# Two transformer stacks: masked attention, then gated convolution, attention and routed experts

A Trainium2 kernel in Tile, and a series of changes to it. Each change is traced through the code, then its result is given.

`Weights` streams fp32 weight chunks through four `raw` slots on the sync queue; ScalarE and VectorE split each chunk into float32r `whi` and `wlo` parts. TensorE forms each projection from three matmuls per 128 weight rows that accumulate in a PSUM `acc` tile, which an `evac` function then consumes. `tick`, called between groups of matmuls, writes the next split, runs functions deferred by `later`, and advances the generators at the head of `side` and `bg`, so attention work is interleaved with projections. Each phase has its own SBUF pool, `p1` to `p10`, and the relative-position bias rows go through DRAM tiles `scr`, from which `skew` loads them one element further along per partition. Semaphores come from the framework's record of which instruction reads and writes each tile, and a tile takes its slot at its first write.

## The inputs

The reference program's inputs, by name, type and shape:

~~~text
x: float32 [1, 256, 1024]
rel_bias: float32 [32, 24]
norm_mix: float32 [2, 1024]
norm_ffn: float32 [2, 1024]
a_w_qkv: float32 [1, 1024, 4608]
a_q_gain: float32 [1, 64]
a_k_gain: float32 [1, 64]
a_w_o: float32 [1, 512, 1024]
b_w_qkv: float32 [1, 1024, 3072]
b_q_gain: float32 [1, 64]
b_k_gain: float32 [1, 64]
b_w_o: float32 [1, 1024, 1024]
ffn_w1: float32 [2, 1024, 4096]
ffn_w2: float32 [2, 4096, 1024]
meta_tokens_2: float32 [16, 1024]
emb_ln_g_2: float32 [1024]
emb_ln_b_2: float32 [1024]
rel_bias_2: float32 [32, 8]
w_in_2: float32 [2, 1024, 3840]
conv_dw_2: float32 [2, 31, 512]
conv_b_2: float32 [2, 512]
conv_ln_g_2: float32 [2, 512]
conv_ln_b_2: float32 [2, 512]
sinks_2: float32 [2, 8]
w_attn_proj_2: float32 [2, 512, 1024]
w_conv_proj_2: float32 [2, 512, 1024]
w_out_2: float32 [2, 1024, 1024]
ln1_g_2: float32 [2, 1024]
ln1_b_2: float32 [2, 1024]
ffn_w_gate_2: float32 [1, 1024, 2816]
ffn_w_up_2: float32 [1, 1024, 2816]
ffn_w_down_2: float32 [1, 2816, 1024]
router_2: float32 [1, 1024, 8]
moe_w_gate_2: float32 [1, 8, 1024, 1408]
moe_w_up_2: float32 [1, 8, 1024, 1408]
moe_w_down_2: float32 [1, 8, 1408, 1024]
ln2_g_2: float32 [2, 1024]
ln2_b_2: float32 [2, 1024]
~~~

## The kernel

This version passes the check below. Parts that the changes do not touch are left out, as marked.

~~~python
import math
from contextlib import ExitStack
import numpy as np
import concourse.bass as bass
import concourse.tile as tile
from concourse import mybir
from concourse._compat import with_exitstack
from concourse.masks import make_identity
import concourse._compat as _compat
def _warn_once_fixed(msg, *args, **kwargs):
    kwargs.pop("level", None)
    pass
_compat.warn_once_per_call_stack = _warn_once_fixed
_compat.log.warn_once_per_call_stack = _warn_once_fixed
try:
    import concourse.bass as _b
    _b.log.warn_once_per_call_stack = _warn_once_fixed
except Exception:
    pass
F = mybir.dt.float32
FR = mybir.dt.float32r
BF = mybir.dt.bfloat16
I32 = mybir.dt.int32
U32 = mybir.dt.uint32
AF = mybir.ActivationFunctionType
OP = mybir.AluOpType
AX = mybir.AxisListType
D = 1024
S = 256
M = 16
L = M + S
HD = 64
NEG = -1e30
ALPHA = 4 ** 0.25
KF = 0.703952253
KT = 4
CW = 512
PT = 2
RAWB = 4
HB = 6
VL = 383
def _bucket(d, most):
    n = np.maximum(d, 0)
    nf = np.maximum(n, 1).astype(np.float32)
    large = 16 + (np.log(nf / np.float32(16)) / np.float32(math.log(most / 16))
                  * np.float32(16)).astype(np.int32)
    return np.where(n < 16, n, np.minimum(large, 31))
def distance_tables():
    d = 255 - np.arange(VL)
    def hot(dist, most, ok):
        t = np.zeros((33, len(dist)), np.float32)
        i = np.arange(len(dist))
        t[_bucket(dist, most)[ok], i[ok]] = 1.0
        t[32, ~ok] = 1.0
        return t
    dm = 271 - np.arange(271)
    dd = 15 - np.arange(31)
    return np.concatenate([
        hot(d, 2048, (d >= 0) & (d <= 128)),
        hot(d, 2048, (d >= 0) & (d % 4 == 0)),
        hot(d, 2048, (d >= 0) & (d % 16 == 0)),
        hot(d, 2048, d >= 0),
        hot(d, 128, (d >= 0) & (d < 128)),
        hot(dm, 128, dm >= 0),
        hot(dd, 128, dd >= 0),
    ], axis=1)
class Weights:
    def __init__(self, nc, raws, parts):
        self.nc, self.raws, self.parts = nc, raws, parts
        self.plan, self.raw, self.hl = [], {}, {}
        self.loaded = self.split = self.piece = self.used = self.live = 0
    def add(self, w, rows, c0, cols):
        for c in range(c0, c0 + cols, CW):
            cw = min(CW, c0 + cols - c)
            for k in range(0, rows // 128, KT):
                kt = min(KT, rows // 128 - k)
                self.plan.append((w, k, kt, c, cw))
    def load(self):
        while self.loaded < len(self.plan) and self.loaded < self.split + RAWB:
            w, k, kt, c, cw = self.plan[self.loaded]
            t = self.raws.tile([128, KT, CW], F, name="raw", bufs=RAWB)
            v = w.rearrange("(k p) c -> p k c", p=128)[:, k:k + kt, c:c + cw]
            self.nc.sync.dma_start(t[:, :kt, :cw], v)
            self.raw[self.loaded] = t
            self.loaded += 1
    def step(self):
        i = self.split
        if i >= len(self.plan) or self.live >= HB:
            return False
        nc = self.nc
        _, _, kt, _, cw = self.plan[i]
        self.load()
        k0 = self.piece
        k1 = min(kt, k0 + PT)
        hi = self.parts.tile([128, PT, CW], FR, name="whi", bufs=HB)[:, :k1 - k0, :cw]
        lo = self.parts.tile([128, PT, CW], FR, name="wlo", bufs=HB)[:, :k1 - k0, :cw]
        self.hl.setdefault(i, []).append((hi, lo))
        self.live += 1
        r = self.raw[i][:, k0:k1, :cw]
        nc.scalar.activation(hi, r, AF.Copy)
        nc.vector.tensor_tensor(lo, r, hi.bitcast(F), op=OP.subtract)
        self.piece = k1
        if k1 == kt:
            self.piece = 0
            del self.raw[i]
            self.split += 1
            self.load()
        return True
    def get(self, w, k, c):
        i = self.used
        assert self.plan[i][0] is w and self.plan[i][1] == k and self.plan[i][3] == c, (self.plan[i], k, c)
        while self.split <= i:
            assert self.step()
        kt, cw = self.plan[i][2], self.plan[i][4]
        return kt, cw, [(self.hl[i][j // PT][0][:, j % PT], self.hl[i][j // PT][1][:, j % PT]) for j in range(kt)]
    def done(self):
        self.live -= len(self.hl.pop(self.used))
        self.used += 1
@with_exitstack
def two_stacks_kernel(ctx: ExitStack, tc: tile.TileContext, tables,
# ... lines 121 to 127 left out
    consts = ctx.enter_context(tc.tile_pool(name="consts", bufs=1))
    state = ctx.enter_context(tc.tile_pool(name="state", bufs=1))
    raws = ctx.enter_context(tc.tile_pool(name="raws", bufs=RAWB))
    parts = ctx.enter_context(tc.tile_pool(name="parts", bufs=HB))
    work = ctx.enter_context(tc.tile_pool(name="work", bufs=2))
    psum = ctx.enter_context(tc.tile_pool(name="psum", bufs=1, space=bass.MemoryType.PSUM))
    dram = ctx.enter_context(tc.tile_pool(name="dram", bufs=1, space=bass.MemoryType.DRAM))
    ctx.enter_context(tc.manual_schedule())
    V, A, T, G = nc.vector, nc.scalar, nc.tensor, nc.gpsimd
    W = Weights(nc, raws, parts)
# ... lines 138 to 146 left out
    A_COLS = [c + 512 * g for g in range(3) for c in (0, 1536)] + [3072, 3584, 4096]
    B_COLS = [0, 1024, 2048, 512, 1536, 2560]
# ... lines 149 to 158 left out
    def expert_plan(wt):
        for e in range(8):
            for c in range(0, 1408, CW):
                cw = min(CW, 1408 - c)
                wt.add(mg[e], D, c, cw)
                wt.add(mu[e], D, c, cw)
            wt.add(md[e], 1408, 0, D)
    for l in range(2):
# ... lines 167 to 171 left out
        if l == 0:
            for c in range(0, 2816, CW):
                cw = min(CW, 2816 - c)
                W.add(fg, D, c, cw)
                W.add(fu, D, c, cw)
            W.add(fd, 2816, 0, D)
        else:
            expert_plan(W)
    pend, bg, side = [], [], []
    clock = [0]
    weights = [W]
    def tick(n=1):
        clock[0] += 1
        weights[0].step()
        due = [f for t, f in pend if t <= clock[0]]
        pend[:] = [p for p in pend if p[0] > clock[0]]
        for f in due:
            f()
        for q in [side] + [bg] * n:
            if q and next(q[0], "end") == "end":
                q.pop(0)
    def later(f, n=1):
        pend.append((clock[0] + n, f))
    def drain(n=1):
        while bg or pend or side:
            tick(n)
    def flush():
        while pend:
            tick(0)
    def pipe(n, stages, offs):
        for s in range(n + max(offs)):
            for st, off in zip(stages, offs):
                if 0 <= s - off < n:
                    st(s - off)
            yield
    def wstat(w, rows, c0, cols, X, n, evac, nt=1, fine=0):
        nk = rows // 128
        for c in range(c0, c0 + cols, CW):
            acc = {}
            for k in range(0, nk, KT):
                kt, cw, ws = weights[0].get(w, k, c)
                sub = 1 if (c - c0) // CW < fine else kt
                for j0 in range(0, kt, sub):
                    for m in range(cw // 128):
                        if k + j0 == 0:
                            acc[m] = psum.tile([128, 512], F, name="acc", bufs=4)
                        o = acc[m][:, :n]
                        ms = slice(m * 128, m * 128 + 128)
                        for j in range(j0, j0 + sub):
                            xh, xl = X(k + j)
                            hi, lo = ws[j]
                            T.matmul(o, lhsT=hi[:, ms], rhs=xh, start=(k + j == 0), stop=False)
                            T.matmul(o, lhsT=hi[:, ms], rhs=xl, start=False, stop=False)
                            T.matmul(o, lhsT=lo[:, ms], rhs=xh, start=False, stop=(k + j == nk - 1))
                        if k + j0 + sub == nk:
                            evac((c - c0) // 128 + m, o)
                        if m == cw // 128 - 1 and j0 + sub == kt:
                            weights[0].done()
                        if sub > 1 or m % 4 == 3 or m == cw // 128 - 1:
                            tick(nt)
    def xstat(w, rows, c, X, toks, evac, nt=1):
        acc = {}
        nk = rows // 128
        for k in range(0, nk, KT):
            kt, cw, ws = weights[0].get(w, k, c)
            for tt in range(toks):
                if k == 0:
                    acc[tt] = psum.tile([128, 512], F, name="acc", bufs=4)
                o = acc[tt][:, :cw]
                ts = slice(tt * 128, tt * 128 + 128)
                for j in range(kt):
                    xh, xl = X(k + j)
                    hi, lo = ws[j]
                    T.matmul(o, lhsT=xh[:, ts], rhs=hi, start=(k + j == 0), stop=False)
                    T.matmul(o, lhsT=xh[:, ts], rhs=lo, start=False, stop=False)
                    T.matmul(o, lhsT=xl[:, ts], rhs=hi, start=False, stop=(k + j == nk - 1))
                    if toks == 1 and j == 1 and kt > 2:
                        tick(nt)
                if k + kt == nk:
                    evac(tt, o)
                if tt == toks - 1:
                    weights[0].done()
                tick(nt)
    ident = consts.tile([128, 128], F, name="ident")
    make_identity(nc, ident)
    h = state.tile([128, 8, L], F, name="h")
    pool = ctx.enter_context(ExitStack())
    p1 = pool.enter_context(tc.tile_pool(name="p1", bufs=1))
    xin = p1.tile([128, 2, 1536], F, name="v")[:, :, :D]
    for t in range(2):
        nc.sync.dma_start(xin[:, t], x[0, t * 128:t * 128 + 128])
    pa = p1.tile([128, 512], F, name="zn", bufs=3)[:36, :128]
    A.dma_start(pa[0:16], norm_mix.rearrange("l (k p) -> (l k) p", p=128))
    A.dma_start(pa[16:32], norm_ffn.rearrange("l (k p) -> (l k) p", p=128))
    for i, gn in enumerate((a_q_gain, a_k_gain, b_q_gain, b_k_gain)):
        A.dma_start(pa[32 + i:33 + i].rearrange("o (s d) -> o s d", s=2),
                    bass.AP(tensor=gn.tensor, offset=gn.offset, ap=[[64, 1], [0, 2], [1, 64]]))
    W.load()
    rel1 = consts.tile([33, 24], F, name="rel1")
    G.dma_start(rel1[0:32], rel_bias)
    rel2 = consts.tile([33, 8], F, name="rel2")
# ... lines 273 to 275 left out
    iot = consts.tile([128, 128], F, name="iot")
    G.iota(iot, pattern=[[1, 128]], base=0, channel_multiplier=0, allow_small_or_imprecise_dtypes=True)
    before = consts.tile([128, 128], BF, name="before")
    G.memset(before, 1.0)
    G.affine_select(before, before, pattern=[[1, 128]], compare_op=OP.is_gt, fill=0.0, base=0, channel_multiplier=-1)
    ones = consts.tile([128, 128], BF, name="ones")
    G.memset(ones, 1.0)
    onesd = consts.tile([128, 128], F, name="onesd")
    V.memset(onesd, 1.0 / D)
    onesc = consts.tile([128, 128], F, name="onesc")
    V.memset(onesc, 1.0 / 512)
    par = consts.tile([128, 36], F, name="par")
    for k in range(8):
        p = psum.tile([128, 512], F, name="st", bufs=3)
# ... lines 290 to 292 left out
        if k == 0:
            p = psum.tile([128, 512], F, name="st", bufs=3)
# ... lines 295 to 297 left out
    def bias_tables():
        for i, (r, h0, nh, o, n) in enumerate((
                (rel1, 0, 8, 0, VL), (rel1, 8, 8, VL, VL), (rel1, 16, 8, 2 * VL, VL), (rel1, 0, 16, 3 * VL, VL),
                (rel2, 0, 8, 4 * VL, VL), (rel2, 0, 8, 5 * VL, 271), (rel2, 0, 8, 5 * VL + 271, 31))):
            hot = p1.tile([128, 384], F, name="pT", bufs=5)
            A.dma_start(hot[:33, :n], tables[:, o:o + n])
            yield
            p = psum.tile([128, 512], F, name="st", bufs=3)
            T.matmul(p[:nh, :n], lhsT=r[:, h0:h0 + nh], rhs=hot[:33, :n], start=True, stop=True)
            t = p1.tile([128, 384], F, name="pT", bufs=5)
            A.activation(t[:nh, :n], p[:nh, :n], AF.Copy)
            scr[i] = dram.tile([nh, n], F, name=f"scr{i}")
            G.dma_start(scr[i], t[:nh, :n])
            if i in (0, 1, 2):
                fill_bias(i)
            yield
    def skew(i, h0, nh, off, n, rows=128):
        a = scr[i][:]
        w = a.ap[0][0]
        return bass.AP(tensor=a.tensor, offset=a.offset + h0 * w + off, ap=[[1, rows], [w, nh], [1, n]])
    parb = consts.tile([128, 104 + 248], F, name="parb")
    sinkb = consts.tile([128, 16], F, name="sinkb")
    rth = consts.tile([128, 64], FR, name="rth")
    rtl = consts.tile([128, 64], FR, name="rtl")
    def late_params():
        pb = p1.tile([128, 384], F, name="pT", bufs=5)[:104, :128]
        for i, (a, n) in enumerate(((emb_ln_g, 8), (emb_ln_b, 8), (ln1_g, 16), (ln1_b, 16), (ln2_g, 16), (ln2_b, 16))):
            r0 = (0, 8, 16, 32, 48, 64)[i]
            v = a.rearrange("(k p) -> k p", p=128) if i < 2 else a.rearrange("l (k p) -> (l k) p", p=128)
            G.dma_start(pb[r0:r0 + n], v)
        for i, a in enumerate((conv_b, conv_ln_g, conv_ln_b)):
            G.dma_start(pb[80 + 8 * i:88 + 8 * i], a.rearrange("l (k p) -> (l k) p", p=128))
        dwr = p1.tile([128, 384], F, name="pT", bufs=5)[:124, :256].rearrange("p (l c) -> p l c", l=2)
        for l in range(2):
            G.dma_start(dwr[:, l], conv_dw[l].rearrange("j (k p) -> (j k) p", p=128))
        G.dma_start(sinkb, bass.AP(tensor=sinks.tensor, offset=sinks.offset, ap=[[0, 128], [1, 16]]))
        rt = p1.tile([128, 384], F, name="pT", bufs=5)[:, :64]
        G.dma_start(rt.rearrange("p (k e) -> p k e", k=8), router[0].rearrange("(k p) e -> p k e", p=128))
        yield
        yield
        p = psum.tile([128, 512], F, name="st", bufs=3)
        T.transpose(p[:, :104], pb, ident[:104, :104])
        for l in range(2):
            T.transpose(p[:, 104 + 124 * l:228 + 124 * l], dwr[:, l], ident[:124, :124])
        V.tensor_copy(parb, p[:, :352])
        yield
        split_into(rth, rtl, rt)
        yield
        mt = [p1.tile([128, 384], F, name="pT", bufs=5)[:M, :256] for _ in range(4)]
        for i in range(4):
            G.dma_start(mt[i], meta_tokens[:, 256 * i:256 * i + 256])
        yield
        yield
        p = psum.tile([128, 512], F, name="st", bufs=3)
        for k in range(8):
            T.transpose(p[:, k * M:k * M + M], mt[k // 2][:, k % 2 * 128:k % 2 * 128 + 128], ident[:M, :M])
        V.tensor_copy(h[:, :, 0:M], p[:, :8 * M].rearrange("p (k t) -> p k t", k=8))
        yield
    def temp(n):
        return work.tile([128, L], F, name="tmp", bufs=6)[:, :n]
    def split_into(hi, lo, src):
        A.activation(hi, src, AF.Copy)
        V.tensor_tensor(lo, src, hi.bitcast(F), op=OP.subtract)
    def rsqrt(xt, y, a):
        V.tensor_scalar(y.bitcast(I32), xt.bitcast(I32), -0.5, float(0x5f1ffff9), op0=OP.mult, op1=OP.add)
        s, c = -1.0, 2.38924456
        for i in range(3):
            V.tensor_tensor(a, y, y, op=OP.mult)
            V.scalar_tensor_tensor(a, a, s, xt, op0=OP.mult, op1=OP.mult)
            V.scalar_tensor_tensor(y, a, c, y, op0=OP.add, op1=OP.mult)
            s, c = -0.5 * KF * KF, 1.5
    def falling(a):
        d = [list(i) for i in a.ap]
        st, n = d[-1]
        return bass.AP(tensor=a.tensor, offset=a.offset + st * (n - 1), ap=d[:-1] + [[-st, n]])
    flip = [0]
    def copy_out(o, i):
        flip[0] ^= 1
        if flip[0]:
            A.activation(o, i, AF.Copy)
        else:
            V.tensor_copy(o, i)
    def new_x():
        return (state.tile([128, 8, L + 2], FR, name="xhi"), state.tile([128, 8, L + 2], FR, name="xlo"))
    def sel_x(xt, a, b):
        return lambda k: (xt[0][:, k, a:b], xt[1][:, k, a:b])
    class Rms:
        def __init__(self, g0):
            self.g0 = g0
            self.x = new_x()
            self.sum = state.tile([128, L], F, name="sum2")[:, :S]
        def add(self, k):
            g = par[:, self.g0 + k:self.g0 + k + 1]
            hk = h[:, k, M:]
            hi, lo = self.x[0][:, k, M:L], self.x[1][:, k, M:L]
            A.activation(hi, hk, AF.Copy, scale=g)
            V.scalar_tensor_tensor(lo, hk, g, hi.bitcast(F), op0=OP.mult, op1=OP.subtract)
            if k == 0:
                A.activation(self.sum, hk, AF.Square)
            else:
                sq = temp(S)
                A.activation(sq, hk, AF.Square)
                V.tensor_tensor(self.sum, self.sum, sq, op=OP.add)
        def end(self):
            p = psum.tile([128, 512], F, name="st", bufs=3)
            T.matmul(p[:, :S], lhsT=onesd, rhs=self.sum, start=True, stop=True)
            self.ms = state.tile([128, L], F, name="sum1")[:, :S]
            V.tensor_scalar(self.ms, p[:, :S], 1e-6, None, op0=OP.add)
        def token_major(self):
            p = psum.tile([128, 512], F, name="st", bufs=3)
            for t in range(2):
                T.transpose(p[:, t * 128:t * 128 + 128], self.ms[:, t * 128:t * 128 + 128], ident)
            xt = work.tile([128, 2], F, name="msxt", bufs=1)
            V.tensor_copy(xt, p.rearrange("p (t c) -> p t c", c=128)[:, 0:2, 0])
            self.e = work.tile([128, 2], F, name="mse", bufs=1)
            V.tensor_scalar(self.e, xt, 1e-6, None, op0=OP.mult)
            y = work.tile([128, 2], F, name="msy", bufs=1)
            rsqrt(xt, y, work.tile([128, 2], F, name="msa", bufs=1))
            self.r = work.tile([128, 2], F, name="msr", bufs=1)
            V.tensor_scalar(self.r, y, KF, None, op0=OP.mult)
        def squared(self):
            y = temp(S)
            rsqrt(self.ms, y, temp(S))
            self.r2 = state.tile([128, L], F, name="mean")[:, :S]
            V.scalar_tensor_tensor(self.r2, y, KF * KF, y, op0=OP.mult, op1=OP.mult)
    class Norm:
        def __init__(self, beta, c0, g0, b0):
            self.beta, self.c0, self.n, self.g0, self.b0 = beta, c0, L - c0, g0, b0
            self.x = new_x()
            for j, p0 in ((L, g0), (L + 1, b0)):
                split_into(self.x[0][:, :, j], self.x[1][:, :, j], parb[:, p0:p0 + 8])
            self.s1 = state.tile([128, L], F, name="sum1")[:, :self.n]
            self.s2 = state.tile([128, L], F, name="sum2")[:, :self.n]
            self.ready = 0
        def col(self, p0, k):
            return parb[:, p0 + k:p0 + k + 1]
        def hk(self, k):
            return h[:, k, self.c0:]
# ... lines 436 to 445 left out
        def shift(self):
# ... lines 447 to 452 left out
            p = psum.tile([128, 512], F, name="st", bufs=3)
# ... lines 454 to 463 left out
        def add(self, k):
            hk = self.hk(k)
            hi, lo = self.x[0][:, k, self.c0:L], self.x[1][:, k, self.c0:L]
            g = self.col(self.g0, k)
            A.activation(hi, hk, AF.Copy, scale=g)
            V.scalar_tensor_tensor(lo, hk, g, hi.bitcast(F), op0=OP.mult, op1=OP.subtract)
            if k == 0:
                A.activation(self.s2, hk, AF.Square)
            else:
                sq = temp(self.n)
                A.activation(sq, hk, AF.Square)
                V.tensor_tensor(self.s1, h[:, 0, self.c0:] if k == 1 else self.s1, hk, op=OP.add)
                V.tensor_tensor(self.s2, self.s2, sq, op=OP.add)
        def end(self):
            n = self.n
            p = psum.tile([128, 512], F, name="st", bufs=3)
            T.matmul(p[:, :n], lhsT=onesd, rhs=self.s1, start=True, stop=True)
            q = psum.tile([128, 512], F, name="st", bufs=3)
            T.matmul(q[:, :n], lhsT=onesd, rhs=self.s2, start=True, stop=True)
            self.mean = state.tile([128, L], F, name="mean")[:, :n]
            self.y = state.tile([128, L], F, name="rstd")[:, :n]
# ... lines 485 to 490 left out
        def fix(self, acc, n, p=128):
            c = work.tile([128, 2], F, name="fixc", bufs=4)[:p]
            A.activation(c, acc[:p, n:n + 2], AF.Copy)
            t = temp(n)[:p]
            V.scalar_tensor_tensor(t, self.mean[:p], c[:, 0:1], acc[:p, :n], op0=OP.mult, op1=OP.subtract)
            V.scalar_tensor_tensor(t, t, -KF, self.y[:p], op0=OP.mult, op1=OP.mult)
            return t, c[:, 1:2]
# ... lines 498 to 509 left out
    def head_scores(qT, kT, i, Lb, mx):
        hp = slice(64 * (i % 2), 64 * (i % 2) + 64)
        j = i // 2
        p = psum.tile([128, 512], F, name="st", bufs=3)
        T.matmul(p[:, 0:128], lhsT=qT[hp, j, 0:128], rhs=kT[hp, j, 0:128], start=True, stop=True)
        T.matmul(p[:, 128:384], lhsT=qT[hp, j, 128:256], rhs=kT[hp, j, 0:256], start=True, stop=True)
        V.tensor_tensor_reduce(Lb[:, 0:128], p[:, 0:128], Lb[:, 0:128], 1.0, -3.0e38, OP.add, OP.max, mx[0])
        V.tensor_tensor_reduce(Lb[:, 128:384], p[:, 128:384], Lb[:, 128:384], 1.0, -3.0e38, OP.add, OP.max, mx[1])
    def softmax_head(P3, mx, den):
        nm = work.tile([128, 2], F, name="nm", bufs=2)
        V.tensor_reduce(nm, mx, AX.X, OP.max, negate=True)
        for t, c in ((0, slice(0, 128)), (1, slice(128, 384))):
            A.activation(P3[:, :, c], P3[:, :, c], AF.Exp, bias=nm[:, t:t + 1], accum_out=den[:, t:t + 1])
        rd = work.tile([128, 2], F, name="rd", bufs=2)
# ... lines 524 to 526 left out
    def head_pv(o, vc, pts, v, half):
        rows = slice(64 * half, 64 * half + 64)
        n = len(pts)
        for g in range(n):
            T.matmul(o[rows, 0:256], lhsT=v[:, 0, vc[g]:vc[g] + 64], rhs=pts[g][:, 0:256], start=(g == 0), stop=False,
                     skip_group_check=True)
            T.matmul(o[rows, 128:256], lhsT=v[:, 1, vc[g]:vc[g] + 64], rhs=pts[g][:, 256:384], start=False,
                     stop=(g == n - 1), skip_group_check=True)
    lgs = {}
    def fill_bias(i):
        if i < 3:
            G.dma_start(lgs[0][:, :, i, 0:128], skew(i, 0, 8, 128, 128))
            G.dma_start(lgs[0][:, :, i, 128:384], skew(i, 0, 8, 0, 256))
        else:
            A.dma_start(lgs[1][:, :, 0, 0:128], skew(3, 0, 16, 128, 128))
            A.dma_start(lgs[1][:, :, 0, 128:384], skew(3, 0, 16, 0, 256))
    def first_layer(l, rms, pool):
        nG, nH = (3, 8) if l == 0 else (1, 16)
        nv = 512 * nG if l == 0 else 1024
        o_kt = 4 if l == 0 else 8
        Lg = pool.tile([128, nH, nG, 384], F, name="Lg")
        lgs[l] = Lg
        v = pool.tile([128, 2, nv], F, name="v")
        Ohi = pool.tile([128, o_kt, S], FR, name="Ohi")
        Olo = pool.tile([128, o_kt, S], FR, name="Olo")
        if l == 0:
            side.append(bias_tables())
            side.append(late_params())
        else:
            fill_bias(3)
        later(rms.end)
        later(rms.token_major, 2)
        Xf = sel_x(rms.x, M, L)
        mx = pool.tile([128, nH, 2, nG], F, name="mx")
        den = pool.tile([128, nH, 2], F, name="den")
        pts, ob = {}, {}
        def qk(dst, gain, scale, turned=lambda a: a):
            gs = work.tile([128, 1], F, name="gs", bufs=2)
            V.tensor_scalar(gs, par[:, gain:gain + 1], scale * KF, None, op0=OP.mult)
            ss = work.tile([128, 2, 8], F, name="ss", bufs=2)
            accs = []
            def evac(tt, acc):
                accs.append(acc)
                sq = pool.tile([128, 512], F, name="zn", bufs=3)
                A.activation(sq, acc, AF.Square)
# ... lines 572 to 576 left out
                y = work.tile([128, 2, 8], F, name="qy", bufs=2)
                rsqrt(ss, y, work.tile([128, 2, 8], F, name="qa", bufs=1))
                for t in range(2):
                    zn = pool.tile([128, 512], F, name="zn", bufs=3)
# ... lines 581 to 584 left out
            def turn(tt, zn):
                p = psum.tile([128, 512], F, name="st", bufs=3)
                for i in range(4):
                    T.transpose(p[:, i * 128:i * 128 + 128], zn[:, i * 128:i * 128 + 128], ident)
                A.activation(turned(dst[:, :, tt * 128:tt * 128 + 128]), p.rearrange("p (i t) -> p i t", i=4),
                             AF.Copy, scale=gs)
            return evac
        def vv(c):
            def evac(tt, acc):
                A.activation(v[:, tt, c:c + 512], acc, AF.Copy, scale=rms.r[:, tt:tt + 1])
            return evac
        def scores(g, q, k, h0):
            def f(i):
                hh = h0 + i
                head_scores(q, k, i, Lg[:, hh, g, :], [mx[:, hh, t, g:g + 1] for t in range(2)])
            return f
        def soft(h0):
            def f(i):
                softmax_head(Lg[:, h0 + i], mx[:, h0 + i], den[:, h0 + i])
            return f
        def turn(h0):
            def f(i):
                pts[h0 + i] = []
                for g in range(nG):
                    p = psum.tile([128, 512], F, name="st", bufs=3)
                    for b in range(3):
                        T.transpose(p[:, b * 128:b * 128 + 128], Lg[:, h0 + i, g, b * 128:b * 128 + 128], ident)
                    t = pool.tile([128, 384], F, name="pT", bufs=5)
# ... lines 613 to 615 left out
        def pv(h0):
            def f(i):
                hh = h0 + i
                if hh % 2 == 0:
                    ob[0] = psum.tile([128, 512], F, name="o", bufs=1)
# ... lines 621 to 625 left out
        def qk_tiles():
            return [pool.tile([128, 4, S], F, name="qk", bufs=4) for _ in range(2)]
# ... lines 628 to 649 left out
        def add_h(m, acc):
            V.tensor_tensor(h[:, m, M:], h[:, m, M:], acc, op=OP.add)
            nrm.add(m)
        wstat(wo[l], 128 * o_kt, 0, D, lambda k: (Ohi[:, k], Olo[:, k]), S, add_h, fine=1)
        return nrm
    def first_ffn(l, nrm, nxt, pool):
        ahi = pool.tile([128, 32, S], FR, name="ahi")
        alo = pool.tile([128, 32, S], FR, name="alo")
        later(nrm.end, 4)
        later(nrm.squared, 5)
        def relu2(m, acc):
            u = temp(S)
            A.activation(u, acc, AF.Relu)
            V.tensor_tensor(u, u, u, op=OP.mult)
            split_into(ahi[:, m], alo[:, m], u)
        wstat(w1[l], D, 0, 4096, sel_x(nrm.x, M, L), S, relu2, fine=1)
        nx = nxt()
        def add_f(m, acc):
            u = temp(S)
            V.tensor_tensor(u, acc, nrm.r2, op=OP.mult)
            nx.real(m, u)
        wstat(w2[l], 4096, 0, D, lambda k: (ahi[:, k], alo[:, k]), S, add_f)
        return nx
    def rms_real(self, m, u):
        V.tensor_tensor(h[:, m, M:], h[:, m, M:], u, op=OP.add)
        self.add(m)
    Rms.real = rms_real
    class EmbNorm(Norm):
        def hk_real(self, k):
            return h[:, k, M:]
        def real(self, m, u):
            V.tensor_tensor(h[:, m, M:], h[:, m, M:], u, op=OP.add)
            assert m < 4 or self.ready == 4
            if m == 3:
                bg.append(self.shift())
            if m >= 4:
                self.add(m)
# ... lines 687 to 691 left out
    with ExitStack() as ph:
        pool = ph.enter_context(tc.tile_pool(name="p2", bufs=1))
        rms = first_ffn(0, nrm, lambda: Rms(8), pool)
    with ExitStack() as ph:
        pool = ph.enter_context(tc.tile_pool(name="p3", bufs=1))
        nrm = first_layer(1, rms, pool)
    with ExitStack() as ph:
        pool = ph.enter_context(tc.tile_pool(name="p4", bufs=1))
        norm = first_ffn(1, nrm, lambda: EmbNorm(1.0, 0, 0, 8), pool)
    def second_layer(l, norm, pool):
        first = l == 0
        c0 = 0 if first else M
        n = L - c0
        gx = pool.tile([128, 4, L + 30], F, name="gx")
        cv = pool.tile([128, 4, L], F, name="cv")
        sga = pool.tile([128, 8, L], F, name="sga")
        sgc = pool.tile([128, 8, L], F, name="sgc")
        qT = pool.tile([128, 4, L], F, name="qT")
        kT = pool.tile([128, 2, 274], F, name="kT")
        vT = pool.tile([128, L], F, name="vT")
        v = pool.tile([128, 3, 128], F, name="v2")
        Lg = pool.tile([128, 8, 418], F, name="Lg2")
        x2 = (pool.tile([128, 8, L], FR, name="x2h"), pool.tile([128, 8, L], FR, name="x2l"))
        V.memset(gx[:, :, 0:30], 0.0)
        V.memset(kT[:, :, 0:1], 0.0)
        A.dma_start(Lg[:, :, 1:17], skew(5, 0, 8, 128, 16))
        A.dma_start(Lg[:, :, 17:145], skew(4, 0, 8, 128, 128))
        A.dma_start(Lg[:, :, 146:162], skew(5, 0, 8, 0, 16))
        A.dma_start(Lg[:, :, 162:418], skew(4, 0, 8, 0, 256))
        V.tensor_copy(Lg[:, :, 0], sinkb[:, 8 * l:8 * l + 8])
        V.tensor_copy(Lg[:, :, 145], sinkb[:, 8 * l:8 * l + 8])
        if first:
            Lm = pool.tile([128, 17], F, name="Lm")
            for g in range(2):
                for pr in range(2):
                    for mm in range(2):
                        hd = 4 * g + 2 * mm + pr
                        r0 = 64 * g + 32 * pr + 16 * mm
                        A.dma_start(Lm[r0:r0 + 16, 1:17], skew(6, hd, 1, 0, 16, rows=16)[:, 0])
                        A.dma_start(Lm[r0:r0 + 16, 0:1], bass.AP(
                            tensor=sinks.tensor, offset=sinks.offset + 8 * l + hd, ap=[[0, 16], [1, 1]]))
        later(norm.end, 2)
        bg.append(iter([0, 0, 0]))
        bg.append(norm.normalise(x2))
        bv = {}
        def val(m, acc):
            t, bv[m] = norm.fix(acc, L)
            wb = pool.tile([128, 4], F, name="wb")
            bv[m] = wb[:, m:m + 1]
            return t
        wb = pool.tile([128, 4], F, name="wb")
        def value(m, acc):
            c = work.tile([128, 2], F, name="fixc", bufs=4)
            A.activation(c, acc[:, L:L + 2], AF.Copy)
            A.activation(wb[:, m:m + 1], acc[:, L + 1:L + 2], AF.Copy)
            t = temp(L)
            V.scalar_tensor_tensor(t, norm.mean, c[:, 0:1], acc[:, :L], op0=OP.mult, op1=OP.subtract)
            V.scalar_tensor_tensor(gx[:, m, 30:], t, -KF, norm.y, op0=OP.mult, op1=OP.mult)
        def gate(m, acc):
            t, b = norm.fix(acc, L)
            A.activation(t, t, AF.Sigmoid, bias=b)
            V.scalar_tensor_tensor(gx[:, m, 30:], gx[:, m, 30:], wb[:, m:m + 1], t, op0=OP.add, op1=OP.mult)
# ... lines 754 to 756 left out
        def dw(j, m):
            i = 104 + 124 * l + 4 * j + m
            return parb[:, i:i + 1]
# ... lines 760 to 768 left out
        def conv_norm():
# ... lines 770 to 774 left out
            p = psum.tile([128, 512], F, name="st", bufs=3)
# ... lines 776 to 785 left out
            p = psum.tile([128, 512], F, name="st", bufs=3)
# ... lines 787 to 805 left out
        def sig(dst):
            def f(m, acc):
                A.activation(dst[:, m, c0:], acc, AF.Sigmoid)
            return f
# ... lines 810 to 812 left out
        if first:
            qm = pool.tile([128, 4, M], F, name="qm")
        def qe(m, acc):
            q = qT[:, m, M:].rearrange("p (t c) -> p t c", c=128)
            A.activation(falling(q), acc[:, M - c0:].rearrange("p (t c) -> p t c", c=128), AF.Copy, scale=0.125)
            if first:
                V.tensor_scalar(falling(qm[:, m]), acc[:, 0:M], 0.125, None, op0=OP.mult)
        wstat(win[l], D, 0, 512, Xq, n, qe)
        def kve(m, acc):
            if m == 0:
                for g in range(2):
                    for s in range(2):
                        copy_out(kT[64 * s:64 * s + 64, g, 1:273], acc[64 * g:64 * g + 64])
            else:
                A.activation(vT, acc, AF.Copy)
        wstat(win[l], D, 512, 256, Xk, L, kve)
        def v_turn():
            p = psum.tile([128, 512], F, name="st", bufs=3)
            for b in range(3):
                w = 128 if b < 2 else 16
                T.transpose(p[:w, b * 128:b * 128 + 128], vT[:, b * 128:b * 128 + w], ident)
            V.tensor_copy(v[:, 0:2], p[:, 0:256].rearrange("p (a b) -> p a b", a=2))
            V.tensor_copy(v[:16, 2], p[:16, 256:384])
            yield
        mx = pool.tile([128, 8, 2], F, name="mx2")
        den = pool.tile([128, 8, 2], F, name="den2")
        C = (slice(0, 145), slice(145, 418))
        pts, ob = {}, {}
        def scores(i):
            hp = slice(64 * (i % 2), 64 * (i % 2) + 64)
            g, m = i // 4, i // 2
            p = psum.tile([128, 512], F, name="st", bufs=3)
# ... lines 845 to 849 left out
        def soft(i):
            nm = work.tile([128, 2], F, name="nm", bufs=2)
# ... lines 852 to 855 left out
            rd = work.tile([128, 2], F, name="rd", bufs=2)
# ... lines 857 to 859 left out
        def turn(i):
            P = Lg[:, i]
            pa_ = psum.tile([128, 512], F, name="st", bufs=3)
# ... lines 863 to 865 left out
            pb_ = psum.tile([128, 512], F, name="st", bufs=3)
            T.transpose(pb_[:16, 0:128], P[:, 129:145], ident)
            T.transpose(pb_[:16, 128:256], P[:, 402:418], ident)
            t = pool.tile([128, 384], F, name="pT", bufs=4)
            copy_out(t, pa_[:, :384])
            u = pool.tile([16, 256], F, name="pTb", bufs=3)
            copy_out(u, pb_[:16, :256])
            pts[i] = (t, u)
        def pv(i):
            if i % 2 == 0:
                ob[0] = psum.tile([128, 512], F, name="o", bufs=1)
# ... lines 877 to 890 left out
        def meta():
            p = psum.tile([128, 512], F, name="st", bufs=3)
# ... lines 893 to 899 left out
            sm = pool.tile([128, 4], F, name="sm")
# ... lines 901 to 907 left out
            p = psum.tile([128, 512], F, name="st", bufs=3)
            T.transpose(p[:16, 0:128], Lm[:, 1:17], ident)
            u = pool.tile([16, 256], F, name="pTb", bufs=3)
# ... lines 911 to 913 left out
            p = psum.tile([128, 512], F, name="st", bufs=3)
# ... lines 915 to 917 left out
            om = pool.tile([128, 4, M], F, name="om")
# ... lines 919 to 929 left out
        def ce(m, acc):
            V.tensor_tensor(sgc[:, m, c0:], acc, sgc[:, m, c0:], op=OP.mult)
        wstat(wcp[l], 512, 0, D, lambda k: (cuh[:, k, c0:], cul[:, k, c0:]), n, ce)
        drain()
        xm = (pool.tile([128, 8, L], FR, name="x2h"), pool.tile([128, 8, L], FR, name="x2l"))
        def ae(m, acc):
            u = temp(n)
            V.tensor_tensor(u, acc, sga[:, m, c0:], op=OP.mult)
            V.tensor_tensor(u, u, sgc[:, m, c0:], op=OP.add)
            split_into(xm[0][:, m, c0:], xm[1][:, m, c0:], u)
# ... lines 940 to 943 left out
    def second_ffn(norm, pool):
        ahi = pool.tile([128, 22, L], FR, name="ahi")
        alo = pool.tile([128, 22, L], FR, name="alo")
        x2 = (pool.tile([128, 8, L], FR, name="x2h"), pool.tile([128, 8, L], FR, name="x2l"))
# ... lines 948 to 952 left out
        for c in range(0, 2816, CW):
            cw = min(CW, 2816 - c)
            sg = pool.tile([128, 4, L], F, name="sg", bufs=2)
            early = c == 0
            def ge(m, acc):
                if early:
                    t, b = norm.fix(acc, L)
                    A.activation(sg[:, m], t, AF.Silu, bias=b)
                else:
                    A.activation(sg[:, m], acc, AF.Silu)
            def ue(m, acc):
                if early:
                    t, b = norm.fix(acc, L)
                    V.scalar_tensor_tensor(t, t, b, sg[:, m], op0=OP.add, op1=OP.mult)
                else:
                    t = temp(L)
                    V.tensor_tensor(t, sg[:, m], acc, op=OP.mult)
                split_into(ahi[:, c // 128 + m], alo[:, c // 128 + m], t)
            Xc, nn = (Xd, L + 2) if early else (X2, L)
            wstat(fg, D, c, cw, Xc, nn, ge, fine=early)
            wstat(fu, D, c, cw, Xc, nn, ue)
            if early:
                while bg:
                    tick()
        nrm = Norm(ALPHA, 0, 48, 64)
        wstat(fd, 2816, 0, D, lambda k: (ahi[:, k], alo[:, k]), L, nrm.evac)
        return nrm
    with ExitStack() as ph:
        pool = ph.enter_context(tc.tile_pool(name="p5", bufs=1))
        norm = second_layer(0, norm, pool)
    with ExitStack() as ph:
        pool = ph.enter_context(tc.tile_pool(name="p6", bufs=1))
        norm = second_ffn(norm, pool)
    with ExitStack() as ph:
        pool = ph.enter_context(tc.tile_pool(name="p7", bufs=1))
        norm = second_layer(1, norm, pool)
    pool = ctx.enter_context(tc.tile_pool(name="p8", bufs=1))
    yt = pool.tile([128, 2, D], F, name="yt")
    grow = pool.tile([128, D], F, name="grow")
    brow = pool.tile([128, D], F, name="brow")
    for t, a in ((grow, ln2_g), (brow, ln2_b)):
        A.dma_start(t, bass.AP(tensor=a.tensor, offset=a.offset + D, ap=[[0, 128], [1, D]]))
    p = psum.tile([128, 512], F, name="acc", bufs=4)
    for k in range(8):
        xh, xl = norm.x[0][:, k, M:], norm.x[1][:, k, M:]
        ks = slice(8 * k, 8 * k + 8)
        T.matmul(p[:8, :S + 2], lhsT=rth[:, ks], rhs=xh, start=(k == 0), stop=False)
        T.matmul(p[:8, :S + 2], lhsT=rth[:, ks], rhs=xl, start=False, stop=False)
        T.matmul(p[:8, :S + 2], lhsT=rtl[:, ks], rhs=xh, start=False, stop=(k == 7))
    tick()
    tick()
    norm.end()
    sel = pool.tile([128, 2, 8], F, name="sel")
    comb = pool.tile([128, 2, 8], F, name="comb")
    rk = pool.tile([128, 2, 8], F, name="rk")
    cnt = pool.tile([128, 1], I32, name="cnt")
    def route():
# ... lines 1010 to 1012 left out
        q = psum.tile([128, 512], F, name="st", bufs=3)
        for i in range(2):
            T.transpose(q[:, 8 * i:8 * i + 8], t[:, 128 * i:128 * i + 128], ident[:8, :8])
        lg = pool.tile([128, 2, 8], F, name="lg")
        V.tensor_copy(lg, q[:, :16].rearrange("p (t e) -> p t e", t=2))
        yield
        m8 = pool.tile([128, 2, 8], F, name="m8")
        i8 = pool.tile([128, 2, 8], U32, name="i8")
        for i in range(2):
            V.max(m8[:, i], lg[:, i])
        yield
        for i in range(2):
            V.max_index(i8[:, i], m8[:, i], lg[:, i])
        gt = pool.tile([128, 2, 4], F, name="gt")
# ... lines 1027 to 1029 left out
        f8 = pool.tile([128, 2, 2], F, name="f8")
# ... lines 1031 to 1033 left out
        s2 = pool.tile([128, 2, 2, 8], F, name="s2")
# ... lines 1035 to 1038 left out
        sb = pool.tile([128, 2, 8], BF, name="sb")
        V.tensor_copy(sb, sel)
        yield
        q = psum.tile([128, 512], F, name="st", bufs=3)
# ... lines 1043 to 1054 left out
        mc = pool.tile([128, 1], F, name="mc")
# ... lines 1056 to 1065 left out
    for j in range(2):
        for t in range(2):
            q = psum.tile([128, 512], F, name="acc", bufs=4)
# ... lines 1069 to 1073 left out
    def experts(pool, base):
        if base:
            V.tensor_scalar(rk, rk, -float(base), None, op0=OP.add)
        oht = pool.tile([128, 8, 2, 128], F, name="oht")
        xg, oh, ya = {}, {}, {}
        def gather(e):
            oh[e] = pool.tile([128, 2, 2, 128], FR, name="oh")
# ... lines 1081 to 1085 left out
            xg[e] = (pool.tile([128, 8, 2, 128], FR, name="xgh", bufs=2),
                     pool.tile([128, 8, 2, 128], FR, name="xgl", bufs=2))
            for k in range(8):
                q = psum.tile([128, 512], F, name="acc", bufs=4)
# ... lines 1090 to 1097 left out
            for i in range(2):
                ohg = pool.tile([128, 2, 128], F, name="ohg", bufs=2)
# ... lines 1100 to 1103 left out
                q = psum.tile([128, 512], F, name="acc", bufs=4)
# ... lines 1105 to 1108 left out
        def expert(e):
            i = e % 2
            X = lambda k: tuple(t[:, k, i] for t in xg[e - i])
            aTh = pool.tile([128, 11, 128], FR, name="aTh")
            aTl = pool.tile([128, 11, 128], FR, name="aTl")
            su = {}
            def ge(_, acc):
                su[0] = pool.tile([128, 512], F, name="su", bufs=2)[:, :acc.shape[1]]
                A.activation(su[0], acc, AF.Silu)
            def ue(c):
                def f(_, acc):
                    n = acc.shape[1]
                    a = pool.tile([128, 512], F, name="a", bufs=2)[:, :n]
                    V.tensor_tensor(a, su[0], acc, op=OP.mult)
                    def turn():
                        q = psum.tile([128, 512], F, name="acc", bufs=4)
                        for j in range(n // 128):
                            T.transpose(q[:, 128 * j:128 * j + 128], a[:, 128 * j:128 * j + 128], ident)
                        j0 = c // 128
                        split_into(aTh[:, j0:j0 + n // 128], aTl[:, j0:j0 + n // 128],
                                   q[:, :n].rearrange("p (j s) -> p j s", s=128))
# ... lines 1130 to 1136 left out
            ys = pool.tile([128, D], F, name="ys", bufs=1)
            def de(c):
                def f(_, acc):
                    A.activation(ys[:, c:c + 512], acc, AF.Copy)
                    def scatter():
                        for t in range(2):
                            if e == 0:
                                nm = "o" if (t, c) == (1, 512) else "st"
                                ya[t, c] = psum.tile([128, 512], F, name=nm, bufs=1 if nm == "o" else 3)
                            T.matmul(ya[t, c], lhsT=oht[:, e, t], rhs=ys[:, c:c + 512], start=(e == 0), stop=(e == 7),
                                     skip_group_check=True)
# ... lines 1148 to 1164 left out
    with ExitStack() as ph:
        experts(ph.enter_context(tc.tile_pool(name="p9", bufs=1)), 0)
    most = nc.values_load(cnt[0:1, 0:1], min_val=0, max_val=S)
    with tc.If(most > 128):
# ... lines 1169 to 1171 left out
        with ExitStack() as ph:
            experts(ph.enter_context(tc.tile_pool(name="p10", bufs=1)), 128)
    bs = pool.tile([128, 2, 2, 6], F, name="bs")
    mv = pool.tile([128, 2, 2], F, name="mv")
# ... lines 1176 to 1179 left out
    v1 = pool.tile([128, 2], F, name="v1")
    V.tensor_scalar(v1, mv[:, :, 1], 1e-5, None, op0=OP.add)
    r1 = pool.tile([128, 2], F, name="r1")
    rsqrt(v1, r1, pool.tile([128, 2], F, name="a1"))
# ... lines 1184 to 1191 left out
_INS = ["x", "rel_bias", "norm_mix", "norm_ffn", "a_w_qkv", "a_q_gain", "a_k_gain", "a_w_o", "b_w_qkv",
# ... lines 1193 to 1196 left out
_OUTS = [((1, 256, 1024), "float32")]
def kernel(**inputs):
# ... lines 1199 to 1204 left out
    for name, a in [("tables", distance_tables())] + [(n, np.ascontiguousarray(inputs[n])) for n in _INS]:
        arrays[f"in_{name}_dram"] = a
        args.append(nc.dram_tensor(f"in_{name}_dram", a.shape, _mybir.dt.from_np(a.dtype), kind="ExternalInput").ap())
    for i, (shape, dtype) in enumerate(_OUTS):
        dt = _mybir.dt.from_np(np.dtype(dtype))
        args.append(nc.dram_tensor(f"out_{i}_dram", shape, dt, kind="ExternalOutput").ap())
# ... lines 1211 to 1215 left out
~~~

## The check

Each version is built for the chip and then run in the instruction-level simulator with its race detector on. The run must end, and the outputs must be finite and agree with the reference within bounds. A version can fail by a data race (a PSUM bank conflict among them), a semaphore race, a deadlock, NaN or inf, wrong values, a read of memory that it has not written, or a refusal by the build. The simulator fills memory that was never written with NaN and refuses most reads of bytes that still belong to an earlier tile. Tile gives a tile its slot at its first write; tiles of one tag take their slots in the order in which the code first writes them, while other ready work may be reordered; a deadlock over slots is found when the kernel is built.

## Change 1, to the kernel above

~~~diff
--- before.py
+++ after.py
@@ -714,10 +714,10 @@
         x2 = (pool.tile([128, 8, L], FR, name="x2h"), pool.tile([128, 8, L], FR, name="x2l"))
         V.memset(gx[:, :, 0:30], 0.0)
         V.memset(kT[:, :, 0:1], 0.0)
-        A.dma_start(Lg[:, :, 1:17], skew(5, 0, 8, 128, 16))
-        A.dma_start(Lg[:, :, 17:145], skew(4, 0, 8, 128, 128))
-        A.dma_start(Lg[:, :, 146:162], skew(5, 0, 8, 0, 16))
-        A.dma_start(Lg[:, :, 162:418], skew(4, 0, 8, 0, 256))
+        G.dma_start(Lg[:, :, 1:17], skew(5, 0, 8, 128, 16))
+        G.dma_start(Lg[:, :, 17:145], skew(4, 0, 8, 128, 128))
+        G.dma_start(Lg[:, :, 146:162], skew(5, 0, 8, 0, 16))
+        G.dma_start(Lg[:, :, 162:418], skew(4, 0, 8, 0, 256))
         V.tensor_copy(Lg[:, :, 0], sinkb[:, 8 * l:8 * l + 8])
         V.tensor_copy(Lg[:, :, 145], sinkb[:, 8 * l:8 * l + 8])
         if first:
@@ -727,8 +727,8 @@
                     for mm in range(2):
                         hd = 4 * g + 2 * mm + pr
                         r0 = 64 * g + 32 * pr + 16 * mm
-                        A.dma_start(Lm[r0:r0 + 16, 1:17], skew(6, hd, 1, 0, 16, rows=16)[:, 0])
-                        A.dma_start(Lm[r0:r0 + 16, 0:1], bass.AP(
+                        G.dma_start(Lm[r0:r0 + 16, 1:17], skew(6, hd, 1, 0, 16, rows=16)[:, 0])
+                        G.dma_start(Lm[r0:r0 + 16, 0:1], bass.AP(
                             tensor=sinks.tensor, offset=sinks.offset + 8 * l + hd, ap=[[0, 16], [1, 1]]))
         later(norm.end, 2)
         bg.append(iter([0, 0, 0]))
~~~

In `second_layer`, the DMAs that fill `Lg` from `scr[4]` and `scr[5]`, and those that fill `Lm` from `scr[6]` and `sinks`, are issued from the GpSimd queue instead of the ScalarE queue. Two things are to be checked: whether each load through `skew` still waits until the store into its `scr` tile has landed, and whether every reader of `Lg` and `Lm` waits for these loads.

`bias_tables` stores each tile with `G.dma_start(scr[i], t[:nh, :n])`, and `side` advances one step per `tick`. The store into `scr[6]` is step 14, and `wstat(w1[l], D, 0, 4096, ...)` alone ticks 64 times, so all three stores are written before `second_layer`. `skew` takes `a.tensor` from the `scr` tile, so each load is recorded as its reader. The Trainium skill's page "DMA: Bandwidth & Descriptors" says that a shared queue does not order two DMAs and that the full completion count does; the load waits for that count, whichever engine issues it.

The four loads fill columns 1 to 16, 17 to 144, 146 to 161 and 162 to 417 of `Lg`, and two `V.tensor_copy` lines fill 0 and 145. The eight values of `r0` cover the 128 rows of `Lm`. `turn` reads `P[:, 129:145]` and `meta` reads `Lm[:, 1:17]`, later and through the same tiles, so both wait. The stores and the readers of pool `p4`, or of `p6` in the second call, for which the loads wait, are all written earlier.

Verdict: it passes the check.

Result: the version passed the check.

## Change 2, to the kernel above

~~~diff
--- before.py
+++ after.py
@@ -300,7 +300,7 @@
                 (rel1, 0, 8, 0, VL), (rel1, 8, 8, VL, VL), (rel1, 16, 8, 2 * VL, VL), (rel1, 0, 16, 3 * VL, VL),
                 (rel2, 0, 8, 4 * VL, VL), (rel2, 0, 8, 5 * VL, 271), (rel2, 0, 8, 5 * VL + 271, 31))):
             hot = p1.tile([128, 384], F, name="pT", bufs=5)
-            A.dma_start(hot[:33, :n], tables[:, o:o + n])
+            nc.sync.dma_start(hot[:33, :n], tables[:, o:o + n])
             yield
             p = psum.tile([128, 512], F, name="st", bufs=3)
             T.matmul(p[:nh, :n], lhsT=r[:, h0:h0 + nh], rhs=hot[:33, :n], start=True, stop=True)
~~~

In `bias_tables`, the DMA that loads each `hot` tile from `tables` is issued from the sync queue, which also carries the `raw` weight loads, instead of the ScalarE queue. Two things are to be checked: whether no wait ahead of a `hot` load on the sync queue depends on work behind that load, and whether each `hot` takes its `pT` slot only after that slot's earlier tile is last read.

The sync queue carries the `xin` loads and the `raw` loads. A `raw` load is written only while `self.loaded < self.split + RAWB`, so all splitting instructions of the chunk four before it are already written. A split is written only while `live` is below `HB`, so the matmuls reading the `whi` and `wlo` tiles six before are written too. Waits ahead of a `hot` load therefore lead to earlier work, and `tables` is an input.

Of `bias_tables`, step 2i+1 writes `hot`; step 2i+2 reads it in `T.matmul`, writes `t` and reads `t` in the store. When the next `hot` is written, every read of its earlier `pT` tiles is written. `late_params` stands second in `side` and starts afterwards. The layer's `turn` needs a head's scores in all three groups, hence six q and k blocks of `A_COLS`; `xstat` ticks four times per block, 24 in all, and the last `hot` comes at step 13. So the tile whose slot a `hot` takes has its last reader earlier.

Verdict: it passes the check.

Result: the version passed the check.

## Change 3, on top of change 1

~~~diff
--- before.py
+++ after.py
@@ -300,7 +300,7 @@
                 (rel1, 0, 8, 0, VL), (rel1, 8, 8, VL, VL), (rel1, 16, 8, 2 * VL, VL), (rel1, 0, 16, 3 * VL, VL),
                 (rel2, 0, 8, 4 * VL, VL), (rel2, 0, 8, 5 * VL, 271), (rel2, 0, 8, 5 * VL + 271, 31))):
             hot = p1.tile([128, 384], F, name="pT", bufs=5)
-            A.dma_start(hot[:33, :n], tables[:, o:o + n])
+            nc.sync.dma_start(hot[:33, :n], tables[:, o:o + n])
             yield
             p = psum.tile([128, 512], F, name="st", bufs=3)
             T.matmul(p[:nh, :n], lhsT=r[:, h0:h0 + nh], rhs=hot[:33, :n], start=True, stop=True)
@@ -550,8 +550,8 @@
         Ohi = pool.tile([128, o_kt, S], FR, name="Ohi")
         Olo = pool.tile([128, o_kt, S], FR, name="Olo")
         if l == 0:
-            side.append(bias_tables())
-            side.append(late_params())
+            bg.append(bias_tables())
+            bg.append(late_params())
         else:
             fill_bias(3)
         later(rms.end)
@@ -727,8 +727,8 @@
                     for mm in range(2):
                         hd = 4 * g + 2 * mm + pr
                         r0 = 64 * g + 32 * pr + 16 * mm
-                        G.dma_start(Lm[r0:r0 + 16, 1:17], skew(6, hd, 1, 0, 16, rows=16)[:, 0])
-                        G.dma_start(Lm[r0:r0 + 16, 0:1], bass.AP(
+                        A.dma_start(Lm[r0:r0 + 16, 1:17], skew(6, hd, 1, 0, 16, rows=16)[:, 0])
+                        A.dma_start(Lm[r0:r0 + 16, 0:1], bass.AP(
                             tensor=sinks.tensor, offset=sinks.offset + 8 * l + hd, ap=[[0, 16], [1, 1]]))
         later(norm.end, 2)
         bg.append(iter([0, 0, 0]))
~~~

The `hot` loads move to the sync queue, `bias_tables` and `late_params` move from the `side` list to `bg`, and the `Lm` loads return to the ScalarE queue. Two things are to be checked: whether the `scores` queued in `bg` read their `qk` tiles before later tiles need those four slots, and whether no `hot` load waits on work behind it.

`first_layer` appends `bias_tables` and `late_params` to `bg` before any projection, and `tick` advances only `q[0]`. They take 15 and 8 steps, so the first group's `pipe` starts at step 24; its first four steps write nothing, and its eight heads, one per step, end at step 35. `xstat` ticks four times per block of `A_COLS`; at the default `nt=1` the third group's q is block five, ticks 17 to 20. The `A.activation(turned(...` that first writes it thus precedes the first group's last reads, while the four `qk` slots hold two groups' tiles.

That activation waits. `tc.manual_schedule()` keeps ScalarE's instructions and the matmuls in the order in which the code writes them. Behind it stand the splits `nc.scalar.activation(hi, r, AF.Copy)`; projection matmuls starve, and the score matmuls behind them never free a `qk` slot. Unsplit chunks hold all four `raw` slots, so the next sync load waits too.

Any earlier tile in a `hot` load's `pT` slot is read in earlier steps, and the `raw` loads ahead of it wait for splits written earlier, so that place holds. The first circle deadlocks the build.

Verdict: it deadlocks.

Result: the version deadlocked.

~~~text
DeadlockException: Deadlock detected!
Tile raw_913 (needed by I-914, InstDMACopy from kernel.py::83) is waiting for a slot of tag 'raw' (without tag= or offset=, a tile's tag is its name) of pool 'raws' (bufs=4); all of that tag's slots are held by raw_658, raw_727, raw_790, raw_860.
Tile qk_745 (needed by I-895, InstActivation from kernel.py::589) is waiting for a slot of tag 'qk' (without tag= or offset=, a tile's tag is its name) of pool 'p1' (bufs=4); all of that tag's slots are held by qk_208, qk_209, qk_487, qk_488.
If the tiles on a line above must be live at the same time, raise bufs= for their tag or give some of them another tag.
  line 1211, in kernel: with _tile.TileContext(nc) as tc:
~~~

## Change 4, to the kernel above

~~~diff
--- before.py
+++ after.py
@@ -65,40 +65,55 @@
         hot(dd, 128, dd >= 0),
     ], axis=1)
 class Weights:
-    def __init__(self, nc, raws, parts):
-        self.nc, self.raws, self.parts = nc, raws, parts
+    def __init__(self, nc, pool, parts):
+        self.nc, self.parts = nc, parts
+        self.rings = [(pool, RAWB, [])]
         self.plan, self.raw, self.hl = [], {}, {}
         self.loaded = self.split = self.piece = self.used = self.live = 0
-    def add(self, w, rows, c0, cols):
-        for c in range(c0, c0 + cols, CW):
-            cw = min(CW, c0 + cols - c)
-            for k in range(0, rows // 128, KT):
-                kt = min(KT, rows // 128 - k)
-                self.plan.append((w, k, kt, c, cw))
+    def add(self, w, rows, c0, cols, width=CW, whole=False):
+        for c in range(c0, c0 + cols, width):
+            cw = min(width, c0 + cols - c)
+            kg = KT * CW // width
+            for k in range(0, rows // 128, kg):
+                self.plan.append((w, k, min(kg, rows // 128 - k), c, cw, whole))
+    def free(self, i):
+        return self.used > i if self.plan[i][5] else self.split > i
     def load(self):
-        while self.loaded < len(self.plan) and self.loaded < self.split + RAWB:
-            w, k, kt, c, cw = self.plan[self.loaded]
-            t = self.raws.tile([128, KT, CW], F, name="raw", bufs=RAWB)
+        while self.loaded < len(self.plan):
+            ring = [r for r in self.rings if len(r[2]) < r[1] or self.free(r[2][-r[1]])]
+            if not ring:
+                return
+            pool, bufs, held = ring[-1]
+            w, k, kt, c, cw, _ = self.plan[self.loaded]
+            t = pool.tile([128, KT * CW], F, name="raw", bufs=bufs)
+            t = t[:, :kt * cw].rearrange("p (k c) -> p k c", c=cw)
             v = w.rearrange("(k p) c -> p k c", p=128)[:, k:k + kt, c:c + cw]
-            self.nc.sync.dma_start(t[:, :kt, :cw], v)
+            self.nc.sync.dma_start(t, v)
             self.raw[self.loaded] = t
+            held.append(self.loaded)
             self.loaded += 1
     def step(self):
+        self.load()
         i = self.split
-        if i >= len(self.plan) or self.live >= HB:
+        if i >= self.loaded or (self.live >= HB and not self.plan[i][5]):
             return False
         nc = self.nc
-        _, _, kt, _, cw = self.plan[i]
-        self.load()
+        _, _, kt, _, cw, whole = self.plan[i]
+        if whole:
+            self.split += 1
+            return True
         k0 = self.piece
-        k1 = min(kt, k0 + PT)
-        hi = self.parts.tile([128, PT, CW], FR, name="whi", bufs=HB)[:, :k1 - k0, :cw]
-        lo = self.parts.tile([128, PT, CW], FR, name="wlo", bufs=HB)[:, :k1 - k0, :cw]
-        self.hl.setdefault(i, []).append((hi, lo))
+        k1 = min(kt, k0 + max(1, PT * CW // cw) if cw > CW else k0 + PT)
+        n = (k1 - k0) * cw
+        hi = self.parts.tile([128, PT * CW], FR, name="whi", bufs=HB)[:, :n]
+        lo = self.parts.tile([128, PT * CW], FR, name="wlo", bufs=HB)[:, :n]
         self.live += 1
-        r = self.raw[i][:, k0:k1, :cw]
+        r = self.raw[i][:, k0:k1].rearrange("p k c -> p (k c)")
         nc.scalar.activation(hi, r, AF.Copy)
         nc.vector.tensor_tensor(lo, r, hi.bitcast(F), op=OP.subtract)
+        hl = self.hl.setdefault(i, [0])
+        hl[0] += 1
+        hl += [(hi[:, j * cw:j * cw + cw], lo[:, j * cw:j * cw + cw]) for j in range(k1 - k0)]
         self.piece = k1
         if k1 == kt:
             self.piece = 0
@@ -112,9 +127,15 @@
         while self.split <= i:
             assert self.step()
         kt, cw = self.plan[i][2], self.plan[i][4]
-        return kt, cw, [(self.hl[i][j // PT][0][:, j % PT], self.hl[i][j // PT][1][:, j % PT]) for j in range(kt)]
+        if self.plan[i][5]:
+            return kt, cw, [(self.raw[i][:, j],) for j in range(kt)]
+        return kt, cw, self.hl[i][1:]
     def done(self):
-        self.live -= len(self.hl.pop(self.used))
+        i = self.used
+        if self.plan[i][5]:
+            del self.raw[i]
+        else:
+            self.live -= self.hl.pop(i)[0]
         self.used += 1
 @with_exitstack
 def two_stacks_kernel(ctx: ExitStack, tc: tile.TileContext, tables,
@@ -178,11 +199,12 @@
         else:
             expert_plan(W)
     pend, bg, side = [], [], []
-    clock = [0]
+    clock, steps = [0], [2]
     weights = [W]
     def tick(n=1):
         clock[0] += 1
-        weights[0].step()
+        for _ in range(steps[0]):
+            weights[0].step()
         due = [f for t, f in pend if t <= clock[0]]
         pend[:] = [p for p in pend if p[0] > clock[0]]
         for f in due:
~~~

`Weights` gets flat `raw`, `whi` and `wlo` tiles, a list of rings and an optional whole mode, and `tick` calls `step` twice. Two things are to be checked: whether the flat slices from `step` give `get` the right `k` and columns when `cw` is below `CW` or `kt` is odd, and whether `live`, `free` and `done` keep each slot until its last reader is issued.

Every `add` call leaves `width=CW` and `whole=False`, so `kg` is 4, `cw` never exceeds 512 and a piece is at most `PT` = 2 values of k. `load` packs `kt * cw` elements with row length `cw`, so `k0:k1` is one run of `(k1 - k0) * cw`, the same `n` as in `hi` and `lo`. For 2816 columns the last `cw` is 256, and pair `j` starts at `j * 256`. The 11 k of `md` give `kt` 4, 4 and 3; the 3 becomes pieces of 2 and 1, so `hl` is a count of 2 and three pairs in k order, which `hl[1:]` returns.

Each piece adds one to `live`, and `done` subtracts the count after the chunk's last matmul. `step` refuses at 6, on its second call per `tick` too; with five live, the piece six back is already done. In the one ring of four, `free` requires `split > i`, true only after both splitting instructions of chunk `i`'s last piece. In `get`, only chunk `used` can be partly split, so `live` is at most 1 and `assert self.step()` holds.

Verdict: it passes the check.

Result: the version passed the check.

## Change 5, to the kernel above

~~~diff
--- before.py
+++ after.py
@@ -538,8 +538,8 @@
             G.dma_start(lgs[0][:, :, i, 0:128], skew(i, 0, 8, 128, 128))
             G.dma_start(lgs[0][:, :, i, 128:384], skew(i, 0, 8, 0, 256))
         else:
-            A.dma_start(lgs[1][:, :, 0, 0:128], skew(3, 0, 16, 128, 128))
-            A.dma_start(lgs[1][:, :, 0, 128:384], skew(3, 0, 16, 0, 256))
+            G.dma_start(lgs[1][:, :, 0, 0:128], skew(3, 0, 16, 128, 128))
+            G.dma_start(lgs[1][:, :, 0, 128:384], skew(3, 0, 16, 0, 256))
     def first_layer(l, rms, pool):
         nG, nH = (3, 8) if l == 0 else (1, 16)
         nv = 512 * nG if l == 0 else 1024
~~~

In `fill_bias`, the two DMAs that fill the second mixing layer's `lgs[1]` from `scr[3]` are issued from the GpSimd queue instead of the ScalarE queue. Two things are to be checked: whether both loads wait until the store into `scr[3]` has landed, and whether they write `Lg` only after pool `p2`'s tiles in those bytes are last read and before `head_scores` reads it.

`scr[3]` is stored by `G.dma_start(scr[i], t[:nh, :n])` at step 8 of `bias_tables`, and `side` takes one step per `tick`. `fill_bias(3)` is called in the second `first_layer`, after `wstat(w1[l], D, 0, 4096, ...)` of the first FFN has ticked 64 times. `skew` builds its pattern on `scr[3]`'s own tensor, so both loads are recorded readers and wait for the store's completion semaphore; sharing the GpSimd queue is not what orders them. The patterns reach 128 + 127 + 127 = 382 and 0 + 127 + 255 = 382, the last element of a 383-wide row, over the 16 stored rows.

Pool `p2` holds `ahi` and `alo`, last read by the matmuls of `wstat(w2[l], ...)`, which are written before `p2` closes. The loads are `Lg`'s first writes, so they wait for those reads, and none of those matmuls depends on GpSimd work behind the loads. `head_scores` reads `Lb[:, 0:128]` and `Lb[:, 128:384]`, exactly the two loaded ranges, later in the code; each VectorE read waits for its load.

Verdict: it passes the check.

Result: the version passed the check.

## Change 6, on top of change 1

~~~diff
--- before.py
+++ after.py
@@ -193,7 +193,7 @@
     def later(f, n=1):
         pend.append((clock[0] + n, f))
     def drain(n=1):
-        while bg or pend or side:
+        while bg or pend:
             tick(n)
     def flush():
         while pend:
@@ -273,13 +273,6 @@
     G.dma_start(rel2[0:32], rel_bias_2)
     V.memset(rel1[32:33], NEG)
     V.memset(rel2[32:33], NEG)
-    iot = consts.tile([128, 128], F, name="iot")
-    G.iota(iot, pattern=[[1, 128]], base=0, channel_multiplier=0, allow_small_or_imprecise_dtypes=True)
-    before = consts.tile([128, 128], BF, name="before")
-    G.memset(before, 1.0)
-    G.affine_select(before, before, pattern=[[1, 128]], compare_op=OP.is_gt, fill=0.0, base=0, channel_multiplier=-1)
-    ones = consts.tile([128, 128], BF, name="ones")
-    G.memset(ones, 1.0)
     onesd = consts.tile([128, 128], F, name="onesd")
     V.memset(onesd, 1.0 / D)
     onesc = consts.tile([128, 128], F, name="onesc")
@@ -550,8 +543,8 @@
         Ohi = pool.tile([128, o_kt, S], FR, name="Ohi")
         Olo = pool.tile([128, o_kt, S], FR, name="Olo")
         if l == 0:
-            side.append(bias_tables())
-            side.append(late_params())
+            bg.append(bias_tables())
+            bg.append(late_params())
         else:
             fill_bias(3)
         later(rms.end)
@@ -988,10 +981,17 @@
         norm = second_layer(1, norm, pool)
     pool = ctx.enter_context(tc.tile_pool(name="p8", bufs=1))
     yt = pool.tile([128, 2, D], F, name="yt")
+    iot = pool.tile([128, 128], F, name="iot")
+    G.iota(iot, pattern=[[1, 128]], base=0, channel_multiplier=0, allow_small_or_imprecise_dtypes=True)
+    before = pool.tile([128, 128], BF, name="before")
+    G.memset(before, 1.0)
+    G.affine_select(before, before, pattern=[[1, 128]], compare_op=OP.is_gt, fill=0.0, base=0, channel_multiplier=-1)
+    ones = pool.tile([128, 128], BF, name="ones")
+    G.memset(ones, 1.0)
     grow = pool.tile([128, D], F, name="grow")
     brow = pool.tile([128, D], F, name="brow")
     for t, a in ((grow, ln2_g), (brow, ln2_b)):
-        A.dma_start(t, bass.AP(tensor=a.tensor, offset=a.offset + D, ap=[[0, 128], [1, D]]))
+        G.dma_start(t, bass.AP(tensor=a.tensor, offset=a.offset + D, ap=[[0, 128], [1, D]]))
     p = psum.tile([128, 512], F, name="acc", bufs=4)
     for k in range(8):
         xh, xl = norm.x[0][:, k, M:], norm.x[1][:, k, M:]
~~~

`bias_tables` and `late_params` move from `side` to `bg`, `drain` ignores `side`, `iot`, `before` and `ones` move to pool `p8`, and the `grow` and `brow` loads move to GpSimd. Two things are to be checked: whether the `scores` queued in `bg` read their `qk` tiles before later tiles need those slots, and whether all readers of `iot`, `before` and `ones` follow their writes in `p8`.

Only the head of `bg` advances, once per `tick` at `n=1`. `bias_tables` has 14 yields and `late_params` 7, and each needs one more call to end, so 23 ticks pass before any `scores` queued behind them; the first four steps of `pipe` write nothing, and the first group's eight heads need steps 28 to 35. `qk_tiles` takes two tiles per group from `bufs=4`. The third group's q is the fifth block of `A_COLS`, and `xstat` ends it at tick 20, so the `A.activation(turned(...` that writes it comes before the last of those reads, with 4 of 4 slots held.

ScalarE, whose instructions `tc.manual_schedule()` keeps in the order in which the code writes them, stops there. The splits in `step` stand behind, so projection matmuls get no `whi`, the score matmuls after them free no `qk` slot, and four unsplit `raw` tiles block the sync load. The circle is closed.

The writes of `iot`, `before` and `ones` open `p8`, ahead of `route` and `experts`, and no earlier printed line reads them; that place holds. The deadlock lies in the first layer, long before `p8`.

Verdict: it deadlocks.

Result: the version deadlocked.

~~~text
DeadlockException: Deadlock detected!
Tile raw_906 (needed by I-907, InstDMACopy from kernel.py::83) is waiting for a slot of tag 'raw' (without tag= or offset=, a tile's tag is its name) of pool 'raws' (bufs=4); all of that tag's slots are held by raw_651, raw_720, raw_783, raw_853.
Tile qk_738 (needed by I-888, InstActivation from kernel.py::582) is waiting for a slot of tag 'qk' (without tag= or offset=, a tile's tag is its name) of pool 'p1' (bufs=4); all of that tag's slots are held by qk_201, qk_202, qk_480, qk_481.
If the tiles on a line above must be live at the same time, raise bufs= for their tag or give some of them another tag.
  line 1211, in kernel: with _tile.TileContext(nc) as tc:
~~~
